# A change to a kernel

A Trainium2 kernel in raw Bass. Each change is traced through the code before it is run; then its result is given, and at the end why.

## The inputs

From the reference program:

~~~python
D_MODEL = 1024
BATCH = 1
SEQ = 512
DEPTH = 1
HEAD_DIM = 64
N_SB = 4
N_MOBA = 4
N_FOX = 4
N_DSA = 4
BRANCH_W = 4 * HEAD_DIM
N_BRANCH = 4
Q_BLOCK = 128
MOBA_BLOCK = 256
MOBA_TOPK = 3
MOBA_Q_CHUNK = 32
DSA_TOPK = 256
IDX_HEADS = 8
IDX_DIM = 32
T5_BUCKETS = 32
T5_MAX_DIST = 128
D_FF = 2816
CONV_W = 3
RMS_EPS = 1e-6
NEG_BIG = -1e30
IN_SIZES = (
    [BRANCH_W] * 3
    + [BRANCH_W] * 3
    + [BRANCH_W] * 3 + [N_FOX]
    + [BRANCH_W, HEAD_DIM, HEAD_DIM]
    + [IDX_HEADS * IDX_DIM, IDX_DIM, IDX_HEADS]
)
P_IN = int(sum(IN_SIZES))
IN_SPLITS = tuple(int(v) for v in np.cumsum(IN_SIZES)[:-1])
DEPTH_2 = 2
MIX_WIDTH = D_MODEL
N_GROUPS = 4
GROUP_WIDTH = MIX_WIDTH // N_GROUPS
EPS = 1e-6
ROPE_THETA = 10000.0
MLA_HEADS = 4
MLA_NOPE = 64
MLA_ROPE = 32
MLA_V = GROUP_WIDTH // MLA_HEADS
MLA_Q_LORA = 256
MLA_KV_LORA = 128
ATTN_BLOCK = 128
SG_HEADS = 4
SG_CHUNK = 128
SG_HALF = GROUP_WIDTH
HG_HEADS = 4
HG_KEY = 128
HG_VAL = GROUP_WIDTH // HG_HEADS
RET_QK = 64
def setup_inputs(seed=0):
    out = dict(first_inputs(seed))
    for name, value in second_inputs(seed + 1).items():
        if name != "x":
            out[name + "_2"] = value
    return out
def setup_inputs(seed=0):
    import zlib
    import numpy as np
    out = dict(_drawn_inputs(seed))
    spreads = {}
    factors = {}
    for name, (base, spread) in spreads.items():
        noise = np.random.default_rng([zlib.crc32(name.encode()), seed]).standard_normal(out[name].shape)
        drawn = base * np.exp(spread * noise) if base else spread * noise
        out[name] = __import__('jax').numpy.asarray(drawn.astype(out[name].dtype))
    for name, factor in factors.items():
        out[name] = (out[name] * factor).astype(out[name].dtype)
    return out
~~~

## The kernel

This version passes the check below. Parts that the changes do not touch are left out, as marked.

~~~python
import itertools
from contextlib import ExitStack
import numpy as np
import concourse.bass as bass
from concourse import mybir
F32 = mybir.dt.float32
F32R = mybir.dt.float32r
BF16 = mybir.dt.bfloat16
U8 = mybir.dt.uint8
I32 = mybir.dt.int32
ACT = mybir.ActivationFunctionType
ALU = mybir.AluOpType
AX = mybir.AxisListType
P = 128
S = 512
TT = S // P
# ... lines 17 to 21 left out
NH = 4
# ... lines 23 to 31 left out
MLA_D = 96
TWO_PI = 2.0 * float(np.pi)
LEVELS = [64, 32, 16, 8, 4]
QUAD, DIAGONAL = len(LEVELS), len(LEVELS) + 1
UNIT_LEVELS = len(LEVELS) + 2
# ... lines 37 to 43 left out
UNITS = NH * UNIT_LEVELS
LATENT = 100
A_ROWS = dict(mix=0, ffn=8, fin1=16, fin2=24, conv_b=32)
# ... lines 47 to 109 left out
def level_masks():
    p = np.arange(P)
    lev = [(p[None, :] // m % 2 == 1) & (p[:, None] // m == p[None, :] // m - 1) for m in LEVELS]
# ... lines 113 to 145 left out
    def up(self, *what):
        self.n += self.unit
        if what:
            self.same(*what)
        return self.sem, self.unit
# ... lines 151 to 154 left out
    def at(self, *what):
        known = self.book.known
        if known is None:
            return self.sem, 1
        name, n = known.marks[what]
        return self.book.sems[name], n
    def last(self):
        return self.sem, self.n
def program(nc, x, out, k, scratch, book):
# ... lines 164 to 168 left out
    levels = sb("levels", [P, UNIT_LEVELS * P], U8)
# ... lines 170 to 175 left out
    arena = sb("arena", [P, ARENA])
# ... lines 177 to 194 left out
    def C(name, rows=slice(0, P)):
# ... lines 196 to 198 left out
    def area(n, at=None):
# ... lines 200 to 237 left out
    bias = area(4096).rearrange("p (h u) -> p h u", h=8)
    latents = area(S, gates_at)
    levels_in = area(UNIT_LEVELS * P, gates_at + 2048)
    onehot = area(640, gates_at)
    pick = area(1024, gates_at + 2048 + 4096)
    def operand(at, n=DC):
# ... lines 244 to 274 left out
    hq, hS, hk = chunks(area(2048), 4), chunks(area(2048), 4), chunks(area(2048), 4)
# ... lines 276 to 287 left out
    hE = chunks(area(1024, rw_at))
    qd, off = area(512, scratch_at), area(768)
    kd, kv3 = area(512), area(384)
    dend = area(8)
    hn = chunks(area(1024))
    hT = chunks(area(1024))
# ... lines 294 to 296 left out
    assert hT.shape == gnt.shape
# ... lines 298 to 304 left out
    qh = [hq[:, 0, :], hq[:, 1, :], hq[:, 2, :], hS[:, 0, :]]
    kh = [hk[:, 0, :], hk[:, 1, :], hk[:, 2, :], hS[:, 1, :]]
    mv = [a.rearrange("p (i d) -> p i d", i=2) for a in (hS[:, 2, :], ckv)]
    gnr = [hS[:, 3, :], hq[:, 3, :]]
# ... lines 309 to 326 left out
    V = Engine(book, book.sems["vector_done"], "vector_done")
    A = Engine(book, book.sems["scalar_done"], "scalar_done")
# ... lines 329 to 344 left out
    def _(sp):
# ... lines 346 to 433 left out
        up = k["w_up"][0]
        ffn(up[:, 0:FF], up[:, FF:2 * FF], k["w_down"][0])
        for l in range(LAYERS):
# ... lines 437 to 441 left out
            def tables(n):
                if n == 2:
                    sp.wait_ge(*Q.at("added", "c", DC - 1))
                    load(pos_i.bitcast(I32), k["positions_2"].to_broadcast([P, S]), "pos")
# ... lines 446 to 491 left out
    def _(pool):
        for n in range(book.known.pieces if book.known else 4):
# ... lines 494 to 499 left out
            for q in range(4):
                c = slice(q * PIECE // 4, (q + 1) * PIECE // 4)
                ins = pool.tensor_tensor(wl[:, s, c], raw[:, s, c], wh[:, s, c].bitcast(F32), ALU.subtract)
            ins.then_inc(split, 1)
    @block.tensor
    def _(pe):
# ... lines 506 to 520 left out
        def products(psum, cols, rhs, wait=True, middle=None):
# ... lines 522 to 544 left out
        def fm_steps(key, rhs, ready, order, wide, late):
# ... lines 546 to 552 left out
            for at, end, b in steps:
# ... lines 554 to 557 left out
                for i in order[at:end]:
# ... lines 559 to 561 left out
                    c = slice(i * P, i * P + P)
# ... lines 563 to 578 left out
        def token_major(s, rhs, cols, both_parts=None, middle=None):
            last = len(rhs) - 1
            for tiles in ((0, 2), (1, 3)):
                out = {i: bank[2 * s + i // 2][:, i % 2 * 256:i % 2 * 256 + 256] for i in tiles}
                for i in tiles:
                    t = slice(i * P, i * P + P)
# ... lines 585 to 627 left out
        def grains_tm(key, rhs, ring=2):
# ... lines 629 to 633 left out
            for tiles in ((0, 2), (1, 3)):
                for i in tiles:
                    t = slice(i * P, i * P + P)
# ... lines 637 to 741 left out
        def first_slab(key):
            s = slab_start(key)
            o = [bank[2 * s][:, :], bank[2 * s + 1][:, :]]
            def first(b, i):
                c = slice(i * P, i * P + P)
# ... lines 747 to 854 left out
        def gate_or_branch(what, b, g=0, n=0, middle=None):
            if what == "gate":
                gemm_half(("gate", b, g), xk, n, middle=middle)
            elif what == "table":
# ... lines 859 to 908 left out
        for b in range(6):
# ... lines 910 to 912 left out
            for m in range(4):
                r = slice(32 * m, 32 * m + 32)
# ... lines 915 to 921 left out
        def later(v, middle):
            if v in BEHIND:
                gate_or_branch(*BEHIND[v], middle=middle)
            elif middle:
# ... lines 926 to 940 left out
        def ffn(tag, rhs, after, far, between=lambda q, kk: None):
# ... lines 942 to 948 left out
            for q in range(4):
                s = slab_start((tag, "d", q), True)
                for kk in range(FC // 2):
# ... lines 952 to 989 left out
                    elif done or (q, kk) == (3, 1):
# ... lines 991 to 994 left out
        for l in range(LAYERS):
# ... lines 996 to 1008 left out
            def key_rotation():
                s = slab_start(("rot", 2, l))
                pe.wait_ge(*T.at("evac", "ckv", l))
                pe.matmul(bank[2 * s][:, :], C("swap32", slice(64, 96)), kpe, start=True, stop=True)\
# ... lines 1013 to 1061 left out
            def spatial_biases():
                pe.wait_ge(*T.at("ret_prefix", l))
                hs = C("headsel", slice(0, NH)).rearrange("p (c q) -> p c q", c=2)
# ... lines 1065 to 1092 left out
            def level(n):
                hh, lv = divmod(n, UNIT_LEVELS)
                j = hh * DIAGONAL + lv
                o = SC[n % 2]
                if lv < DIAGONAL:
                    pe.wait_ge(*T.at("lvl_k", hh, lv, l))
# ... lines 1099 to 1111 left out
            def off_blocks(hh, part):
# ... lines 1113 to 1118 left out
                blocks = [(1, kd[:, 0:P]), (2, kd[:, P:2 * P]), (3, kd[:, 2 * P:3 * P]), (2, kvs[:, 0, :]),
# ... lines 1120 to 1127 left out
            def recurrence_out(hh):
# ... lines 1129 to 1136 left out
                for lv in (2, UNIT_LEVELS - 1):
                    pe.wait_ge(*T.at("lvl_used", hh * UNIT_LEVELS + lv, l))
# ... lines 1139 to 1148 left out
            for n in range(UNITS):
                now[0] = n
                hh, lv = divmod(n, UNIT_LEVELS)
# ... lines 1152 to 1164 left out
                fill(2 if n % 2 == 0 and n < 3 * UNIT_LEVELS else 1)
# ... lines 1166 to 1177 left out
            def score_mla(o, hh, i):
                if hh < 2 and i == 0:
                    pe.wait_ge(*T.at("lvl_used", UNITS - 2 + hh, l))
                qk(o, qh[hh][0:MLA_D, :], kh[hh][0:MLA_D, :], i)
                return diagonal(o, i, "causal")
            def chunk(i):
                return slice(i * P, i * P + P)
# ... lines 1185 to 1316 left out
    def _(act):
        def copy_pair(key, dst, scale=1.0, f=ACT.Copy):
            s = evac_start(key)
            for b in range(2):
                ins = act.activation(dst[b], bank[2 * s + b][:, :], f, scale=scale)
# ... lines 1322 to 1327 left out
        def first_parts(tag, src, dst, ready="xn", begin=0, scale=1.0):
            for i, a in enumerate(src):
# ... lines 1330 to 1333 left out
                act.activation(dst[:, i, :], a, ACT.Copy, scale=scale).then_inc(*A.up("xh", tag, i))
        def normed_input(tag, after, c, gain, dst, first_gain=None):
            act.wait_ge(*A.at("added", after, c))
            act.activation(dst[:, c, :], h[:, c, :], ACT.Copy, scale=gain[:, c:c + 1]).then_inc(*A.up("xh", tag, c))
            square(tag, c)
            if first_gain is not None:
                act.activation(sq2[:, c % 2, :], h[:, c, :], ACT.Square, scale=first_gain[:, c:c + 1])\
                    .then_inc(*A.up("sq", tag, 1, c))
        def square(tag, c):
            if c >= 2:
                act.wait_ge(*A.at("summed", tag, max(c - 2, 1)))
# ... lines 1345 to 1353 left out
        def root(psum, *what, log=nrm[:, 0, :], y=nrm[:, 1, :]):
            ln_exp()
            act.wait_ge(*A.at(*what))
            act.activation(log, psum, ACT.Ln, bias=eps[:, 0:1]).then_inc(*A.up())
            act.wait_ge(*A.last())
            act.activation(y, log, ACT.Exp, scale=-0.5).then_inc(*A.up("rt", *what[1:]))
# ... lines 1360 to 1362 left out
        def attention(tag, between, begun=None):
            def expo(u):
# ... lines 1365 to 1368 left out
                act.activation(lprob[:, u % 2, 0:n], SC[u % 2][:, 0:n], ACT.Exp, bias=stat[:, u % 2, 1:2],
# ... lines 1370 to 1385 left out
        def attentions(tags, between):
            m = NH * TT
            def expo(v):
# ... lines 1389 to 1392 left out
                act.activation(a, a, other_table(ACT.Exp), bias=stat[:, u % 2, 1:2], accum_out=stat[:, u % 2, 2:3])\
# ... lines 1394 to 1416 left out
        def gate_on(b, g, dst):
# ... lines 1418 to 1420 left out
            for c in range(2):
                act.activation(dst[:, c, :], bank[2 * s + c][:, :], other_table(ACT.Tanh), scale=0.5)\
                    .then_inc(*A.up(*(("evac", "gate", b, g) if c else ())))
        def decay_table(hh):
            s = evac_start(("fxt", hh))
            act.wait_ge(*A.at("score_used", "mb", 2 * TT * (hh // 2) + 2 * TT - 2 + hh % 2))
            act.activation(bias[:, hh, :], bank[2 * s][:, :], ACT.Copy).then_inc(*A.up("evac", "fxt", hh))
# ... lines 1428 to 1444 left out
        def stick_breaking():
            def soft3(u):
# ... lines 1447 to 1453 left out
                act.activation(a, a, ACT.Exp, scale=-1.0).then_inc(*A.up())
                act.wait_ge(*A.last())
                act.activation(a, a, ACT.Ln, bias=1.0).then_inc(*A.up("soft", u))
            ln_exp()
            soft3(0)
            for u in range(NH * TT):
# ... lines 1460 to 1463 left out
                act.activation(prob[:, u % 2, 0:n], prob[:, u % 2, 0:n], ACT.Exp).then_inc(*A.up("prob", "sb", u))
# ... lines 1465 to 1479 left out
        for j in range(4):
            c = slice(j * 2 * P, j * 2 * P + 2 * P)
# ... lines 1482 to 1486 left out
        for c in range(DC):
            act.wait_ge(*A.at("x_turned", c))
            act.activation(gained[c][0], bank[4 + c % 4][:, :], ACT.Copy, scale=pcol[:, c:c + 1])\
# ... lines 1490 to 1510 left out
        def first_values():
# ... lines 1512 to 1515 left out
            for i in range(TT):
                act.activation(sbv[:, i, :], bank[2 * s + i // 2][:, i % 2 * 256:i % 2 * 256 + 256], ACT.Copy,
                               scale=rcol[:, i:i + 1]).then_inc(*A.up(*(("evac", "sbv") if i == TT - 1 else ())))
# ... lines 1519 to 1521 left out
            act.dma_start(bias, toeplitz).then_inc(*spills.up("bias"))
# ... lines 1523 to 1535 left out
        act.activation(a, a, ACT.Exp, scale=-1.0).then_inc(*A.up())
        act.wait_ge(*A.last())
        act.activation(a, a, ACT.Ln, bias=1.0).then_inc(*A.up("zsoft"))
        def later(v):
# ... lines 1540 to 1542 left out
                gate_on(b, g, gates[:, g % 2 * 2:, :] if b < 3 else late_gates[:, 2 * g:, :])
            if done and done[0] == "table":
                decay_table(done[1])
            if v == 35:
                act.wait_ge(*A.at("lb_in"))
                act.activation(nrm[:, 2, 0:8], nrm[:, 2, 0:8], ACT.Exp).then_inc(*A.up("lb_exp"))
        attentions(("mb", "fx", "ds"), later)
        later(3 * NH * TT)
        def lgain(l, name):
            return lcol[:, l * L_NROWS + L_ROWS[name]:]
        def ffn(tag, after, far, between=lambda n: None):
            root(PT[:, :], "ms", after, 0)
            if after == "fin1":
                root(total[:, 1, :], "second", after, 1)
            for n in range(FC):
                t = tg[:, n % 2, :]
                act.wait_ge(*A.at("scaled_gate", tag, n))
                act.activation(t, t, other_table(ACT.Silu)).then_inc(*A.up("silu", tag, n))
                act.wait_ge(*A.at("product", tag, n))
                act.activation(hidden_at(n, far)[0], t, ACT.Copy).then_inc(*A.up("hh", tag, n))
                between(n)
        def conv_ffn():
            root(PT[:, :], "ms", "ffn", 0)
            for n in range(FC):
                for a in range(2):
                    ch, at = n + a * FC, n % 2 * 2 + a
                    act.wait_ge(*A.at("padded", n, a))
                    act.activation(conv[:, at, :], padded[:, at, 0:S], ACT.Identity, scale=convw[:, 0, ch:ch + 1],
                                   bias=pcol[:, A_ROWS["conv_b"] + ch:A_ROWS["conv_b"] + ch + 1])\
                        .then_inc(*A.up("tap", n, a))
                g = conv[:, n % 2 * 2, :]
                act.wait_ge(*A.at("conv", n, 0))
                act.activation(g, g, other_table(ACT.Gelu)).then_inc(*A.up("gelu", n))
                act.wait_ge(*A.at("product", "c", n))
                act.activation(hidden_at(n, False)[0], g, ACT.Copy).then_inc(*A.up("hh", "c", n))
        def sincos(n):
            if n in range(6, 10):
                act.wait_ge(*A.at("angle", n - 6))
                act.activation(rope[:, n - 6, :], rope[:, n - 6, :], other_table(ACT.Sin)).then_inc(*A.up("sin", n - 6))
        first_parts("out", [mixed[:, i, :] for i in range(2)], mh, "mixed", scale=0.5)
        gate_on(3, 3, late_gates[:, 6:, :])
        first_parts("out", [mixed[:, i, :] for i in range(DC)], mh, "mixed", 2, 0.5)
        for c in range(DC):
            normed_input("ffn", "out", c, pcol[:, A_ROWS["ffn"]:], xh)
        conv_ffn()
        for c in range(DC):
            normed_input("fin1", "c", c, gains2, xh, pcol[:, A_ROWS["fin1"]:])
        for l in range(LAYERS):
            ffn(f"f{l}", "fin1" if l == 0 else f"f1{l}", False, sincos if l == 0 else lambda n: None)
            for c in range(DC):
                normed_input(f"lm{l}", f"f{l}", c, lgain(l, "mix"), xh)
            root(PT[:, :], "ms", f"lm{l}", 0)
            def sigmoids(j):
                act.wait_ge(*A.at("evac", "hf", j, l))
                for i in (2 * j, 2 * j + 1):
                    act.activation(hS[:, i, :], hS[:, i, :], other_table(ACT.Sigmoid)).then_inc(*A.up("sigmoid", i, l))
            def keys(j):
                act.wait_ge(*A.last())
                for i in (2 * j, 2 * j + 1):
                    act.activation(hk[:, i, :], hS[:, i, :], ACT.Identity, scale=lbs[:, l, 2, i:i + 1],
                                   bias=lbs[:, l, 1, i:i + 1]).then_inc(*A.up("hk", i, l))
            def logs(j):
                for i in (2 * j, 2 * j + 1):
                    act.wait_ge(*A.at("forget", i, l))
# ... lines 1607 to 1614 stand in the diff
            def rows_in(name, dst, f=ACT.Copy):
                s = evac_start((name, l))
                for i in range(TT):
                    act.activation(dst[:, i, :], bank[2 * s + i // 2][:, i % 2 * 256:i % 2 * 256 + 256], f,
                                   scale=rcol[:, i:i + 1]).then_inc(*A.up(*(("evac", name, l) if i == TT - 1 else ())))
            def level_copy(n):
                hh, lv = divmod(n, UNIT_LEVELS)
                act.wait_ge(*A.at("lvl", n, l))
                m = LEVELS[lv]
                src = SC[n % 2][:, :].rearrange("p (i t) -> p i t", i=TT)
                dst = scT[:, hh % 2, :].rearrange("p (i t) -> p i t", i=TT)
                if lv == 0 and hh >= 2:
                    act.wait_ge(*A.at("hg_pv", hh - 2, l))
                starts = range(0, P, 2 * m)
                for a in starts:
                    ins = act.activation(dst[a:a + m, :, a + m:a + 2 * m], src[a:a + m, :, a + m:a + 2 * m], ACT.Copy)
                    ins.then_inc(*A.up(*(("lvl_used", n, l) if a == starts[-1] else ())))
            def latent_in(n):
                if done_at["uq", 0, l] == n:
                    s = evac_start(("uq", 0, l))
                    act.wait_ge(*A.at("lvl", 3 * UNIT_LEVELS - 1, l))
                    for hh in range(NH):
                        ins = act.activation(qh[hh][0:HD, :], bank[2 * s + hh // 2][hh % 2 * HD:hh % 2 * HD + HD, :],
                                             ACT.Copy, scale=MLA_D ** -0.5)
                        ins.then_inc(*A.up(*(("evac", "uq", 0, l) if hh == 3 else ())))
                if done_at["rot", 0, l] == n:
                    s = evac_start(("rot", 0, l))
                    for hh in range(NH):
                        ins = act.activation(qh[hh][HD:MLA_D, :], bank[2 * s][32 * hh:32 * hh + 32, :], ACT.Copy,
                                             scale=MLA_D ** -0.5)
                        ins.then_inc(*A.up(*(("evac", "rot", 0, l) if hh == 3 else ())))
                if done_at["uk", l] == n:
                    s = evac_start(("uk", l))
                    for hh in range(NH):
                        ins = act.activation(kh[hh][0:HD, :], bank[2 * s + hh // 2][hh % 2 * HD:hh % 2 * HD + HD, :],
                                             ACT.Copy)
                        ins.then_inc(*A.up(*(("evac", "uk", l) if hh == 3 else ())))
                if done_at["uv", l] == n:
                    copy_pair(("uv", l), [a.rearrange("p i d -> p (i d)") for a in mv])
            def group_square(tag, c, dst, src):
                act.activation(dst, src, ACT.Square).then_inc(*A.up("gsq", tag, c, l))
            sigmoids(0)
            ln_exp()
            keys(0)
            logs(0)
            act.wait_ge(*A.at("rcol", l))
            act.activation(rcol[:, :], PT[:, 0:TT], ACT.Copy).then_inc(*A.up("rcol_in", l))
            sigmoids(1)
            ln_exp()
            keys(1)
            head_exps(0)
            act.wait_ge(*A.at("rcol_in", l))
            def carried_keys(hh):
                act.wait_ge(*A.at("kd", hh, l))
                kvs = kv3.rearrange("p (c t) -> p c t", c=3)
                for c, src, end in ((0, kd[:, 0:P], 1), (1, kd[:, P:2 * P], 2), (2, kvs[:, 0, :], 2)):
                    if c == 2:
                        act.wait_ge(*A.last())
                    act.activation(kvs[:, c, :], src, ACT.Copy, scale=dend[:, end:end + 1])\
                        .then_inc(*A.up(*(("kv3", hh, l) if c == 2 else ())))
            def exps(n):
                hh, lv = divmod(n, UNIT_LEVELS)
                j = hh * DIAGONAL + lv
                if lv == QUAD:
                    act.wait_ge(*A.at("lvl_d", hh, lv, l))
                    act.wait_ge(*A.at("lvl", n - 2, l))
# ... lines 1681 to 1687 stand in the diff
            carried_keys(0)
            for n in range(UNITS):
                hh, lv = divmod(n, UNIT_LEVELS)
                if n + 1 < UNITS:
                    exps(n + 1)
                if lv == DIAGONAL and hh < NH - 1:
                    carried_keys(hh + 1)
                if n == 3 * UNIT_LEVELS + 2:
                    act.wait_ge(*A.at("evac", "rot", 2, l))
                    act.wait_ge(*A.at("lvl", 3 * UNIT_LEVELS - 1, l))
                    for i in range(NH):
                        act.activation(kh[i][64:96, :], kpe, ACT.Copy)\
                            .then_inc(*A.up(*(("k_rot", l) if i == NH - 1 else ())))
                if lv in (1, 2, 3):
                    level_copy(n - 1)
                if lv in (2, 4):
                    act.wait_ge(*A.at("off", hh, lv // 4, l))
                    if lv == 2 and hh:
                        act.wait_ge(*A.at("hg_pv", hh - 1, l))
                    a, b = (0, 512) if lv == 2 else (512, 768)
                    act.activation(off[:, a:b], PT[:, 0:b - a], ACT.Copy).then_inc(*A.up("offs", hh, lv // 4, l))
                if lv == 4 and hh < NH - 1:
                    head_exps(hh + 1)
                if n == 1:
                    logs(1)
                if n == 2:
                    act.wait_ge(*A.at("evac", "ckv", l))
                    for i, t in enumerate((gnt[:, 1, :], qtmp)):
                        act.activation(t, cq[:, i, :], ACT.Square).then_inc(*A.up("sq", f"q{l}", i))
                    act.activation(gnt[:, 0, :], ckv, ACT.Square).then_inc(*A.up("sq", f"kv{l}", 0))
                if n == 4:
                    root(OB[:, :], "ms", f"q{l}")
                if n == 7:
                    root(OB[:, :], "ms", f"kv{l}", log=hn[:, 0, :], y=hn[:, 1, :])
                if n == 15:
                    first_parts(f"q{l}", two(cq), op_hi)
                if n == 16:
                    first_parts(f"kv{l}", [ckv], op_hi[:, 2:, :])
                if done_at["hi", l] == n - 1:
                    rows_in("hi", hi)
                if done_at["rv", l] == n - 1:
                    rows_in("rv", rv)
                latent_in(n - 1)
                if (hh, lv) == (2, 3):
                    act.wait_ge(*A.at("hg_pv", 1, l))
                    act.activation(hn[:, 0, :], OB[:, :], ACT.Copy).then_inc(*A.up("gin", "h", 0, l))
                    act.wait_ge(*A.last())
                    group_square("h", 0, gnt[:, 0, :], hn[:, 0, :])
                if (hh, lv) == (2, 6):
                    root(PT[:, :], "gms", "h", 0, l)
            latent_in(UNITS - 1)
            def begun():
                act.wait_ge(*A.at("hg_pv", 3, l))
                act.activation(hn[:, 1, :], OB[:, :], ACT.Copy).then_inc(*A.up("gin", "h", 1, l))
                act.wait_ge(*A.last())
                group_square("h", 1, gnt[:, 0, :], hn[:, 1, :])
            def gelu_or_silu(name, dst, f):
                act.wait_ge(*A.at("evac", name, l))
                for c in range(2):
                    act.activation(dst[:, c, :], dst[:, c, :], f).then_inc(*A.up(*((name, l) if c else ())))
            def lout_first(i):
                src = (cq, zu, hgate, rgate)[i // 2][:, i % 2, :]
                act.activation(lout_operand(i)[0], src, ACT.Copy).then_inc(*A.up("xh", f"lout{l}", i))
            def between(u):
                if u == 0:
# ... lines 1753 to 1761 left out
                if u == 1:
                    for c in range(2):
                        act.wait_ge(*A.at("ret_turned", c, l))
                        for hh in (2 * c, 2 * c + 1):
# ... lines 1766 to 1768 left out
                            act.activation(views[0], views[1], ACT.Copy, scale=R("key", hh, 1))\
# ... lines 1770 to 1782 left out
                if u == 8:
                    act.wait_ge(*A.at("sgvar", l))
                    act.activation(sgst[:, :, 3], sgst[:, :, 1], ACT.Ln, bias=eps[:, 0:1]).then_inc(*A.up())
                    act.wait_ge(*A.last())
                    act.activation(sgst[:, :, 3], sgst[:, :, 3], ACT.Exp, scale=-0.5).then_inc(*A.up("sgroot", l))
# ... lines 1788 to 1821 left out
            def gate_half(j, c):
# ... lines 1823 to 1835 left out
                act.activation(scaled[:, c % 4, :], h[:, c, :], ACT.Copy,
                               scale=pcol[:, A_ROWS["fin2"] + c:A_ROWS["fin2"] + c + 1]).then_inc(*A.up("scaled", c))
# ... lines 1838 to 1848 left out
        act.activation(a, bank[2 * pair_of["gate", f"p{LAYERS - 1}", 3]][:, 0:TT], ACT.Ln, bias=eps[:, 0:1]).then_inc(*A.up())
        act.wait_ge(*A.last())
        act.activation(nrm[:, 1, 0:TT], a, ACT.Exp, scale=-0.5).then_inc(*A.up("rt", "fin"))
# ... lines 1852 to 1854 left out
        for i in (2, 3):
            act.activation(outrow[:, i, :], outrow[:, i, :], ACT.Copy, scale=nrm[:, 1, i:i + 1])\
                .then_inc(*A.up("out_ready", i))
    @block.vector
    def _(v):
# ... lines 1860 to 1862 left out
        def last():
            v.wait_ge(*V.last())
        def tt(out, a, b, op, *what):
            v.tensor_tensor(out, a, b, op).then_inc(*V.up(*what))
# ... lines 1867 to 1899 left out
        def rest(tag, i, src, first, dst):
            v.wait_ge(*V.at("xh", tag, i))
            tt(dst, src, first.bitcast(F32), ALU.subtract, "xl", tag, i)
# ... lines 1903 to 1928 left out
        def attentions(runs, emptied, between):
            m = NH * TT
            def peak(w):
# ... lines 1932 to 1938 left out
                if w == 0:
                    v.wait_ge(*V.at("bias"))
# ... lines 1941 to 1960 left out
            for w in range(len(runs) * m):
# ... lines 1962 to 1968 left out
                elif w + 1 < len(runs) * m:
# ... lines 1970 to 1974 left out
        def branch_rest(b):
            for c in range(2):
                at = b % 2 * 2 + c
                v.wait_ge(*V.at("branch_first", b, c))
                tt(op_lo[:, at, :], attn[:, c, :], op_hi[:, at, :].bitcast(F32), ALU.subtract,
# ... lines 1980 to 2000 left out
        for c in range(DC):
            v.wait_ge(*V.at("xh", "gained", c))
            stt(gained[c][1], bank[4 + c % 4][:, :], pcol[:, c:c + 1], gained[c][0].bitcast(F32), ALU.mult,
                ALU.subtract, "xl", "gained", c)
# ... lines 2005 to 2012 left out
        def first_out(key, dst, scale):
            s = evac_start(key)
            for b in range(2):
                stt(dst[:, b, :], bank[2 * s + b][:, :], scale, r, ALU.mult, ALU.mult, *(("evac", *key) if b else ()))
# ... lines 2017 to 2034 left out
        def lower_bounds():
# ... lines 2036 to 2039 left out
            tt(e0, a0, lb_max, ALU.subtract)
            tt(e1, a1, lb_max, ALU.subtract, "lb_in")
# ... lines 2042 to 2059 left out
            tt(lbs[:, 1, 0, :], lb_max, e0, ALU.subtract)
# ... lines 2061 to 2079 left out
        for u in range(NH * TT):
# ... lines 2081 to 2088 left out
            v.tensor_tensor_scan(pr[:, ::-1], sp[:, ::-1], sp[:, ::-1], 0.0, ALU.add, ALU.bypass).then_inc(*V.up())
            last()
            tt(pr, z, pr, ALU.subtract, "score_used", "sb", u)
# ... lines 2092 to 2125 left out
        def decay_sums():
# ... lines 2127 to 2129 left out
            stt(z, z, 0.0, cum[0:NH, :], ALU.min, ALU.subtract)
            last()
            v.tensor_tensor_scan(cum[0:NH, :], z, z, 0.0, ALU.add, ALU.bypass).then_inc(*V.up("cum"))
        def by_distance(first):
            return lambda hh, n: bias[:, first + hh, 0:n][:, ::-1]
# ... lines 2135 to 2151 left out
        attentions((("mb", by_distance(0)), ("fx", lambda hh, n: bias[:, hh, 0:n]), ("ds", by_distance(4))), emptied, later)
        branch_rest(3)
        for g in range(DC // 2):
            gate_branch(3, g, late_gates[:, 2 * g:, :], soft)
            branch_added(3, g, soft)
            for i in (2 * g, 2 * g + 1):
                v.wait_ge(*V.at("xh", "out", i))
                stt(ml[:, i, :], mixed[:, i, :], 0.5, mh[:, i, :].bitcast(F32), ALU.mult, ALU.subtract, "xl", "out", i)
        V.same("mixed_all")
        def normed_rest(tag, c, gain, hi, lo):
            v.wait_ge(*V.at("xh", tag, c))
            last()
            stt(lo[:, c, :], h[:, c, :], gain[:, c:c + 1], hi[:, c, :].bitcast(F32), ALU.mult, ALU.subtract,
                "xl", tag, c)
        def summed(tag, c, n=0):
            part = (sq, sq2)[n]
            v.wait_ge(*V.at("sq", tag, n, c))
            if c:
                last()
                tt(total[:, n, :], part[:, 0, :] if c == 1 else total[:, n, :], part[:, c % 2, :], ALU.add,
                   *(("summed", tag, c) if n == 0 else ()))
            if c == DC - 1:
                V.same("acc", tag, n)
        def added(tag, c, psum, scale, done, *what):
            v.wait_ge(*V.at(*done))
            last()
            stt(h[:, c, :], psum, scale, h[:, c, :], ALU.mult, ALU.add, "added", tag, c)
            if what:
                V.same(*what)
        def slab_added(tag, key, scale, j):
            s = pair_of[(tag, *key, j)]
            added(tag, 2 * j, bank[2 * s][:, :], scale, ("gemm0", tag, *key, j))
            yield 2 * j
            added(tag, 2 * j + 1, bank[2 * s + 1][:, :], scale, ("gemm", tag, *key, j), "evac", tag, *key, j)
            yield 2 * j + 1
        def proj(tag, then, gain, hi, lo):
            for j in range(4):
                for c in slab_added(tag, (), 1.0, j):
                    normed_rest(then, c, gain, hi, lo)
                    summed(then, c)
        def down(tag, scale, then, gain, hi, lo, stats=1, between=lambda q: None):
            for q in range(4):
                between(q)
                for _ in slab_added(tag, ("d",), scale, q):
# ... lines 2196 to 2198 left out
                for c in (2 * q, 2 * q + 1):
                    for n in range(stats):
                        summed(then, c, n)
        def hidden_rest(tag, n, far, a):
            hi, lo = hidden_at(n, far)
            v.wait_ge(*V.at("hh", tag, n))
            tt(lo, a, hi.bitcast(F32), ALU.subtract, "hidden", tag, n)
        r = nrm[:, 1, :]
        def gated(tag, after, far, between=lambda n: None):
# ... lines 2208 to 2250 left out
                hidden_rest("c", n, False, g)
        def tables(n):
            if n in range(1, 5):
                for c in (2 * n - 2, 2 * n - 1):
                    last()
                    stt(h[:, c, :], h[:, c, :], pcol[:, A_ROWS["fin1"] + c:A_ROWS["fin1"] + c + 1], total[:, 0, :],
                        ALU.mult, ALU.mult)
            if n == 5:
                v.wait_ge(*V.at("pos"))
                v.tensor_copy(sq[:, 1, :], pos_i.bitcast(I32)).then_inc(*V.up("pos_in"))
            c1, c2 = 6.28125, 0.0019350051879882812
            c3 = TWO_PI - c1 - c2
            magic = 12582912.0
            if n in range(6, 10):
                col, turns = ((0, 0.25), (0, 0.0), (2, 0.25), (2, 0.0))[n - 6]
                a, q, x = sq[:, 0, :], nrm[:, 2, :], rope[:, n - 6, :]
                last()
                ts(a, sq[:, 1, :], C("cols")[:, col:col + 1], None, ALU.mult, None)
                last()
                ts(q, a, 1.0 / TWO_PI, turns, ALU.mult, ALU.add)
                last()
                ts(q, q, magic, None, ALU.add, None)
                last()
                ts(q, q, -magic, None, ALU.add, None)
                last()
                stt(x, q, -c1, a, ALU.mult, ALU.add)
                last()
                stt(x, q, -c2, x, ALU.mult, ALU.add)
                last()
                stt(x, q, -c3, x, ALU.mult, ALU.add)
                last()
                if turns:
                    ts(x, x, TWO_PI / 4, None, ALU.add, None)
                    last()
                ts(x, x, 3.1415925, -3.1415925, ALU.min, ALU.max, "angle", n - 6)
            if n == 12:
                for m in (1, 3):
                    v.wait_ge(*V.at("sin", m))
                    ts(rope[:, m, :], rope[:, m, :], C("cols")[:, m:m + 1], None, ALU.mult, None, "rope", m)
                v.wait_ge(*V.at("decay"))
        def lgain(l, name):
            return lcol[:, l * L_NROWS + L_ROWS[name]:]
        proj("out", "ffn", pcol[:, A_ROWS["ffn"]:], xh, xl)
        conv_up()
        down("c", 1.0, "fin1", gains2, xh, xl, 2)
        for l in range(LAYERS):
            def g(name):
                return lgain(l, name)
            gated(f"f{l}", "fin1" if l == 0 else f"f1{l}", False, tables if l == 0 else lambda n: None)
            down(f"f{l}", 0.5, f"lm{l}", g("mix"), xh, xl)
            v.memset(hQ, 0.0).then_inc(*V.up())
            v.memset(hK, 0.0).then_inc(*V.up())
            v.memset(scT, 0.0).then_inc(*V.up())
            rstd(PT[:, :], (f"lm{l}", 0), hrstd)
            def rows_out(key, dst, scale=1.0):
                s = evac_start(key)
                for b in range(2):
                    stt(dst[:, b, :], bank[2 * s + b][:, :], scale, hrstd, ALU.mult, ALU.mult)
                V.same("evac", *key)
            def forget(hh):
                f = hS[:, hh, :]
                v.wait_ge(*V.at("hk", hh, l))
                last()
                ts(f, f, lbs[:, l, 1, hh:hh + 1], lbs[:, l, 3, hh:hh + 1], ALU.mult, ALU.max, "forget", hh, l)
            def sums(hh):
# ... lines 2316 to 2327 stand in the diff
                    v.wait_ge(*V.at("off", hh - 1, 1, l))
                last()
                tt(qd, hq[:, hh, :], hT[:, 1, :], ALU.mult)
                tt(kd, hk[:, hh, :], hT[:, 0, :], ALU.mult, "kd", hh, l)
            def split(a, m):
                a = a.rearrange("p (n two m) -> p n two m", two=2, m=m)
                return a[:, :, 0, :], a[:, :, 1, :]
            def place(n):
                hh, lv = divmod(n, UNIT_LEVELS)
                return hh, lv, (hh * DIAGONAL + lv) % 2
            def distances(n):
                hh, lv, j = place(n)
                if lv == QUAD:
                    f4, d4 = (a.rearrange("p (n m) -> p n m", m=4) for a in (hS[:, hh, :], hE[:, j, :]))
                    last()
                    tt(d4, f4, f4[:, :, 1:2].to_broadcast([P, S // 4, 4]), ALU.subtract, "lvl_d", hh, lv, l)
                    return
                m = LEVELS[lv]
                early, late = split(hS[:, hh, :], m)
                e_early, e_late = split(hE[:, j, :], m)
                ref = early[:, :, m - 1:m].to_broadcast([P, S // (2 * m), m])
                last()
                tt(e_late, late, ref, ALU.subtract)
                tt(e_early, ref, early, ALU.subtract, "lvl_d", hh, lv, l)
            def scaled_pair(n):
                hh, lv, j = place(n)
                if lv == QUAD:
                    v.wait_ge(*V.at("lvl_e", hh, lv, l))
                    last()
                    tt(hQ[:, j, :], hQ[:, j, :], hq[:, hh, :], ALU.mult)
                    tt(hK[:, j, :], hK[:, j, :], hk[:, hh, :], ALU.mult, "lvl_k", hh, lv, l)
                    return
                m = LEVELS[lv]
                e_early, e_late = split(hE[:, j, :], m)
                v.wait_ge(*V.at("lvl_e", hh, lv, l))
                before = n - 2 if lv >= 2 else n - 3
                if before >= 0:
                    v.wait_ge(*V.at("lvl", before, l))
                last()
                tt(split(hQ[:, j, :], m)[1], split(hq[:, hh, :], m)[1], e_late, ALU.mult)
                tt(split(hK[:, j, :], m)[0], split(hk[:, hh, :], m)[0], e_early, ALU.mult, "lvl_k", hh, lv, l)
            def masked(n):
                hh, lv, _ = place(n)
                v.wait_ge(*V.at("lvl", n, l))
                if lv == 3:
                    v.wait_ge(*V.at("lvl_used", n - 1, l))
                if lv == 3 and hh >= 2:
                    v.wait_ge(*V.at("hg_pv", hh - 2, l))
                last()
                v.memset(stat[:, 0, 3:4], 0.0).then_inc(*V.up())
                m = levels[:, lv * P:lv * P + P][:, None, :].to_broadcast([P, TT, P])
                v.copy_predicated(scT[:, hh % 2, :].rearrange("p (i t) -> p i t", i=TT), m,
                                  SC[n % 2][:, :].rearrange("p (i t) -> p i t", i=TT)).then_inc(*V.up("lvl_used", n, l))
            def key_rotated():
                s = evac_start(("rot", 2, l))
                t0 = qtmp[64:96, :]
                last()
                tt(t0, bank[2 * s][64:96, :], rope[64:96, 3, :], ALU.mult)
                tt(kpe, kpe, rope[64:96, 2, :], ALU.mult)
                last()
                tt(kpe, kpe, t0, ALU.subtract, "evac", "rot", 2, l)
            def query_turns():
                s = evac_start(("uq", 1, l))
                tt(rqd[:, 0, :], bank[2 * s][:, :], rope[:, 2, :], ALU.mult)
                tt(rqd[:, 1, :], bank[2 * s][:, :], rope[:, 3, :], ALU.mult, "evac", "uq", 1, l)
            def recurrence_normed(c, y, t):
                rstd_last(("h", c, l), None, y, t)
                stt(hn[:, c, :], hn[:, c, :], g("hg")[:, c:c + 1], y, ALU.mult, ALU.mult, "hn", c, l)
            rows_out(("hf", 0, l), hS[:, 0:2, :])
            forget(0)
# ... lines 2398 to 2410 stand in the diff
                if n and (n - 1) % UNIT_LEVELS >= 3:
                    masked(n - 1)
                if n == 0:
                    rows_out(("cq", l), cq)
                    forget(2)
                    forget(3)
                if n == 1:
                    s = evac_start(("ckv", l))
                    tt(ckv, bank[2 * s][:, :], hrstd, ALU.mult)
                    tt(kpe, bank[2 * s + 1][64:96, :], hrstd[64:96, :], ALU.mult, "evac", "ckv", l)
                if n == 2:
                    sums(1)
                if n == 9:
# ... lines 2424 to 2431 stand in the diff
                    rstd_first(OB[:, :], (f"q{l}",))
                if n == 14:
                    rstd_last((f"q{l}",))
                    for i in range(2):
                        stt(cq[:, i, :], cq[:, i, :], g("q")[:, i:i + 1], nrm[:, 1, :], ALU.mult, ALU.mult,
                            "xn", f"q{l}", i)
                if n == 16:
                    for i in range(2):
                        rest(f"q{l}", i, cq[:, i, :], op_hi[:, i, :], op_lo[:, i, :])
                if n == 8:
                    rstd_first(OB[:, :], (f"kv{l}",), hn[:, 1, :], gnt[:, 1, :])
                if n == 15:
                    rstd_last((f"kv{l}",), None, hn[:, 1, :], gnt[:, 1, :])
                    stt(ckv, ckv, g("kv")[:, 0:1], hn[:, 1, :], ALU.mult, ALU.mult, "xn", f"kv{l}", 0)
                if n == 17:
                    rest(f"kv{l}", 0, ckv, op_hi[:, 2, :], op_lo[:, 2, :])
                if done_at["hq", 1, l] == n - 1:
                    rows_out(("hq", 1, l), hq[:, 2:4, :])
                if done_at["rq", l] == n - 1:
                    rows_out(("rq", l), rq)
                if done_at["rk", l] == n - 1:
                    rows_out(("rk", l), rk, HD ** -0.5)
                if n == 8:
                    key_rotated()
                if n - 1 == done_at["uq", 1, l]:
                    query_turns()
                if (hh, lv) == (3, 0):
                    rstd_first(PT[:, :], ("h", 0, l))
                if n == UNITS - 1:
                    masked(n)
            def ret_rotated(n0):
                for n in (n0, n0 + 1):
                    x0 = (rk, rq)[n // 2][:, n % 2, :]
                    t0 = rw[:, n % 2, :]
                    v.wait_ge(*V.at("ret_swap", n, l))
                    last()
                    tt(t0, bank[2 + n % 2][:, :], rope[:, 1, :], ALU.mult)
                    tt(x0, x0, rope[:, 0, :], ALU.mult)
                    last()
                    tt(x0, x0, t0, ALU.add, "ret_rot", n, l)
            def layer_norm(i):
                zi, st = zv[:, i, :], sgst[:, i, :]
                v.tensor_reduce(st[:, 0:1], zi, AX.X, ALU.add).then_inc(*V.up())
                last()
                ts(st[:, 0:1], st[:, 0:1], -1.0 / 256, None, ALU.mult, None)
                last()
                ts(zi, zi, st[:, 0:1], None, ALU.add, None)
                last()
                v.tensor_tensor_reduce(nrm[:, 2, 0:256], zi, zi, 1.0 / 256, 0.0, ALU.mult, ALU.add, st[:, 1:2])\
                    .then_inc(*V.up(*(("sgvar", l) if i == TT - 1 else ())))
                last()
            def gated_group(c):
                stt(gnr[1], bank[2][:, :], g("ret")[:, c:c + 1], nrm[:, 1, :], ALU.mult, ALU.mult)
                last()
                v.wait_ge(*V.at("rg", l))
                tt(rgate[:, c, :], rgate[:, c, :], gnr[1], ALU.mult, "gout", "r", c, l)
            def emptied(u):
                for name, dst in (("zu", zu), ("rg", rgate)):
                    if done_at[name, l] == LATENT + u - 1:
                        last()
                        rows_out((name, l), dst)
            def between(u):
                if u in (11, 12):
                    spatial_out(u - 11)
# ... lines 2496 to 2530 left out
                if u == 3:
                    v.wait_ge(*V.at("sgw_turned", l))
                    tt(sgwT, bank[3][:, :].rearrange("p (h t) -> p h t", h=NH),
                       C("tril")[:, None, :].to_broadcast([P, NH, P]), ALU.mult, "sgwT", l)
# ... lines 2535 to 2542 left out
                if 4 <= u < 8:
# ... lines 2544 to 2551 left out
                    tt(rw[:, w % 2, :].rearrange("p (i t) -> p i t", i=TT),
                       bank[3][:, :].rearrange("p (i t) -> p i t", i=TT),
                       R("within", w)[:, None, :].to_broadcast([P, TT, P]), ALU.mult, "ret_w", w, l)
                if u == 4:
                    for c in range(2):
                        last()
                        tt(rqd[:, c, :].rearrange("p (i t) -> p i t", i=TT),
                           rq[:, c, :].rearrange("p (i t) -> p i t", i=TT),
                           R("query", c)[:, None, :].to_broadcast([P, TT, P]), ALU.mult,
# ... lines 2561 to 2567 left out
            def spatial_out(c):
# ... lines 2569 to 2572 left out
                stt(y.rearrange("p (i t) -> p i t", i=TT), bank[3][:, :].rearrange("p (i t) -> p i t", i=TT),
                    g("sg")[:, c:c + 1], sgbb[:, c:c + 1, :].to_broadcast([P, TT, P]), ALU.mult, ALU.add,
# ... lines 2575 to 2592 left out
            def ple_in(q):
                if q == 3:
                    for n in range(2):
                        v.wait_ge(*V.at("p_first", l, n))
                        tt(op_lo[:, n, :], OB[:, :], op_hi[:, n, :].bitcast(F32), ALU.subtract, "p_split", l, n)
# ... lines 2598 to 2608 left out
            def gate_half(j, c):
# ... lines 2610 to 2620 left out
                summed(f"f1{l + 1}" if l < LAYERS - 1 else "fin", 2 * j + c)
# ... lines 2622 to 2671 left out
~~~

## The check

Each version is built for the chip and then run in the instruction-level simulator with its race detector on. The run must end, and the outputs must be finite and agree with the reference within bounds. A version can fail by a data race, a semaphore race, a deadlock, NaN or inf, wrong values, a read of memory that it has not written, or a refusal by the build. The simulator fills memory that was never written with NaN and refuses most reads of bytes that still belong to an earlier tile. The race detector takes semaphore waits and drains, with what follows from them, as order. Queue order serves between TensorE's matmuls and transposes, except in the row-tile case below; on another engine it does not order a compute instruction's write after an earlier compute instruction's read, whatever the distance. It also counts as data races, when nothing orders them, two engines on one PSUM bank and 32-partition quadrant, reads included; two matmuls from different row tiles of one tiling mode into one bank and quadrant; and two Pool instructions in which different Q7 cores both read or both write the same 16 partitions, the cores being counted from each operand's start partition. A wait on an engine's compute instruction covers its earlier compute instructions. Most reads of SBUF or PSUM bytes last written under another tensor's name are refused, padding included.

## Change 1, to the kernel above

~~~diff
--- before.py
+++ after.py
@@ -1607,8 +1607,13 @@
                     act.activation(hS[:, i, :], hS[:, i, :], ACT.Ln, bias=lbs[:, l, 0, i:i + 1])\
                         .then_inc(*A.up("logf", i, l))
             def head_exps(hh):
-                act.wait_ge(*A.at("tail", hh, l))
-                act.activation(hT[:, 0, :], hT[:, 0, :], ACT.Exp).then_inc(*A.up())
+                act.wait_ge(*A.at("summed", hh, l))
+                if hh:
+                    act.wait_ge(*A.at("kd", hh - 1, l))
+                for i in range(TT):
+                    c = slice(i * P, i * P + P)
+                    act.activation(hT[:, 0, c], hS[:, hh, c], ACT.Exp, scale=-1.0, bias=hS[:, hh, i * P + P - 1:i * P + P])\
+                        .then_inc(*A.up())
                 act.activation(hT[:, 1, :], hS[:, hh, :], ACT.Exp).then_inc(*A.up())
                 ends = hS[:, hh, :].rearrange("p (n m) -> p n m", n=TT)[:, :, P - 1]
                 act.activation(dend[:, 0:TT], ends, ACT.Exp).then_inc(*A.up("head_exp", hh, l))
@@ -1681,7 +1686,24 @@
                     act.activation(hQ[:, j % 2, :], hE[:, j % 2, :], ACT.Exp).then_inc(*A.up())
                     act.activation(hK[:, j % 2, :], hE[:, j % 2, :], ACT.Exp, scale=-1.0)\
                         .then_inc(*A.up("lvl_e", hh, lv, l))
-                if lv < QUAD:
+                if lv == 0:
+                    act.wait_ge(*A.at("summed", hh, l))
+                    if hh:
+                        act.wait_ge(*A.at("lvl_k", hh - 1, 3, l))
+                        act.wait_ge(*A.at("lvl_e", hh - 1, 0, l))
+                    m = LEVELS[0]
+                    ends = hS[:, hh, :].rearrange("p (n m) -> p n m", n=TT)[:, :, m - 1]
+                    act.activation(dend[:, TT:2 * TT], ends, ACT.Copy, scale=-1.0).then_inc(*A.up("minus_ends", hh, l))
+                    for i in range(TT):
+                        c = slice(i * P, i * P + m)
+                        act.activation(hE[:, j % 2, c], hS[:, hh, c], ACT.Exp, scale=-1.0,
+                                       bias=hS[:, hh, i * P + m - 1:i * P + m]).then_inc(*A.up())
+                    act.wait_ge(*A.at("minus_ends", hh, l))
+                    for i in range(TT):
+                        c = slice(i * P + m, i * P + P)
+                        act.activation(hE[:, j % 2, c], hS[:, hh, c], ACT.Exp, bias=dend[:, TT + i:TT + i + 1])\
+                            .then_inc(*A.up(*(("lvl_e", hh, lv, l) if i == TT - 1 else ())))
+                elif lv < QUAD:
                     act.wait_ge(*A.at("lvl_d", hh, lv, l))
                     act.activation(hE[:, j % 2, :], hE[:, j % 2, :], ACT.Exp).then_inc(*A.up("lvl_e", hh, lv, l))
             exps(0)
@@ -2316,12 +2338,8 @@
                 v.wait_ge(*V.at("logf", hh, l))
                 for i in range(TT):
                     f = hS[:, hh, i * P:i * P + P]
-                    v.tensor_tensor_scan(f, f, f, 0.0, ALU.add, ALU.bypass).then_inc(*V.up())
-            def tail(hh):
-                f4 = hS[:, hh, :].rearrange("p (n m) -> p n m", n=TT)
-                last()
-                tt(hT[:, 0, :].rearrange("p (n m) -> p n m", n=TT), f4[:, :, P - 1:P].to_broadcast([P, TT, P]), f4,
-                   ALU.subtract, "tail", hh, l)
+                    v.tensor_tensor_scan(f, f, f, 0.0, ALU.add, ALU.bypass)\
+                        .then_inc(*V.up(*(("summed", hh, l) if i == TT - 1 else ())))
             def carried(hh):
                 v.wait_ge(*V.at("head_exp", hh, l))
                 if hh:
@@ -2398,13 +2416,11 @@
             forget(1)
             rows_out(("hq", 0, l), hq[:, 0:2, :])
             sums(0)
-            tail(0)
-            distances(0)
             rows_out(("hf", 1, l), hS[:, 2:4, :])
             carried(0)
             for n in range(UNITS):
                 hh, lv = divmod(n, UNIT_LEVELS)
-                if n + 1 < UNITS and (n + 1) % UNIT_LEVELS < DIAGONAL:
+                if n + 1 < UNITS and 0 < (n + 1) % UNIT_LEVELS < DIAGONAL:
                     distances(n + 1)
                 if lv < DIAGONAL:
                     scaled_pair(n)
@@ -2424,8 +2440,6 @@
                     sums(2)
                 if n == 11:
                     sums(3)
-                if lv == 3 and hh < NH - 1:
-                    tail(hh + 1)
                 if lv == 5 and hh < NH - 1:
                     carried(hh + 1)
                 if n == 5:
~~~

### Trace

1. Hunks in order.
   - `head_exps`: the wait on "tail" becomes "summed", plus "kd" of hh-1. Four biased Exps write `hT[:, 0, c]` straight from `hS`.
   - `exps`, lv == 0: new branch. It waits on "summed", `("lvl_k", hh - 1, 3, l)` and `("lvl_e", hh - 1, 0, l)`, writes `dend[:, 4:8]`, then writes `hE[:, j % 2]` in eight pieces.
   - `sums`: the last scan gets the mark "summed", and `tail` is deleted.
   - Vector prologue: `tail(0)` and `distances(0)` go.
   - Vector loop: `distances` is skipped at lv 0, and `tail(hh + 1)` at lv 3 goes.

2. Arithmetic of `head_exps`. The old form was exp(f[127] - f). The new form is scale -1.0 with bias `hS[:, hh, i*P+127]`, which gives exp(-f + f[127]). The Trainium skill's page on ScalarE gives `func(scale * in + bias)` with a [128,1] pointer bias. The columns are 127, 255, 383 and 511, one per tile. Values and shapes agree.

3. Order of `head_exps`. Does the new writer of `hT` wait for its readers? The readers are in `carried(hh-1)`: `tt(qd, ..., hT[:, 1, :])`, then `tt(kd, ..., hT[:, 0, :], ..., "kd", hh, l)`. The mark sits on the later one, so it covers both. The source `hS[:, hh]` is complete at "summed", the fourth scan. For hh = 1 the call is at scalar trip 4, with `sums(1)` at vector trip 2 and `kd 0` in the prologue, so nothing cycles. For hh = 3 the call is at trip 18 and `sums(3)` is at trip 11. `carried` still waits on "head_exp". This place is sound.

4. Mark names. Could "summed" with (hh, l) meet `summed(tag, c)`? Those marks carry string tags, and these carry an integer second item, so the keys differ. No printed line waits on "tail" any longer. For lv 0, "lvl_d" is waited on only in the `elif lv < QUAD` branch, which lv 0 no longer reaches. No wait is orphaned.

5. Arithmetic of the lv 0 branch. m = 64. The early half is exp(-f + f[63]), matching the old `ref - early`. The late half is exp(f - f[63]), with the negated value taken from `dend[:, TT + i]`. `dend = area(8)`, so columns 4 to 7 exist. `minus_ends` is written before the wait on its own mark, so the bias pointer is not stale. The early slice is i*128 to i*128+64 and the late slice is the rest, so all 512 columns are covered. The split views in `scaled_pair` match.

6. `dend[:, 4:8]` between heads. The old bias reads belong to the lv 0 Exps of hh-1, whose last one carries ("lvl_e", hh-1, 0). The new wait names exactly that. `head_exps` writes only `dend[:, 0:TT]`. `carried_keys` reads `dend[:, end:end + 1]` with end 1 or 2. These are disjoint from columns 4 to 7.

7. Slots of `hE`. With `LEVELS` of length 5, QUAD = 5, DIAGONAL = 6 and UNIT_LEVELS = 7, j = 6*hh + lv. For hh = 0, lv 0..5 take slots 0,1,0,1,0,1. For hh = 1, lv 0 has j = 6, slot 0. The previous user of slot 0 is therefore lv 4 of head 0, and lv 3 used slot 1. The last reader of slot 0 is vector `scaled_pair(4)`: `tt(split(hQ...)[1], ..., e_late, ...)` and `tt(split(hK...)[0], ..., e_early, ..., "lvl_k", hh, lv, l)`, with mark ("lvl_k", 0, 4). The new branch waits on ("lvl_k", 0, 3), one level too early. Is level 4 covered by another wait?

8. Vector order around it:
   - trip 3: `distances(4)`, then `scaled_pair(3)`, mark lvl_k 3;
   - trip 4: `distances(5)`, mark lvl_d 5, then `scaled_pair(4)`, mark lvl_k 4;
   - trip 5: `scaled_pair(5)`, `masked(4)`, `carried(1)`.

   Scalar order:
   - trip 3: `exps(4)`;
   - trip 4: `exps(5)`, waiting on lvl_d 5 and `("lvl", n - 2)`, which is lvl 3; then off(0, 1), then `head_exps(1)` on summed 1 and kd 0; then `root` on "ms" of q;
   - trip 5: `exps(6)` does nothing, because lv 6 is neither QUAD nor below it;
   - trip 6: `exps(7)`, the new branch, runs before `carried_keys(1)`.

   lvl_d 5 precedes `scaled_pair(4)`. lvl 3 needs only lvl_k 3, so the new wait adds nothing to it. summed 1 is from vector trip 2 and kd 0 is older still. The wait on kd 1, which would cover level 4, comes after `exps(7)`.

9. The removed order. The old lv 0 path had vector `distances(7)` write slot 0 at trip 6 after `last()`, behind `scaled_pair(4)` on the same engine. The scalar engine then waited on lvl_d. Deleting that distance pass removed this order, and the lvl_k wait is the only thing visibly put in its place.

10. Remaining cover: off(hh, 1) at scalar trip lv 4. It would help only if the tensor engine issues `off_blocks(hh, 1)` after `level` of lv 4, which waits on lvl_k 4. The tensor loop lines are left out. Other scalar work consumes tensor results one trip late: `level_copy(n - 1)`, `latent_in(n - 1)` and `done_at[...] == n - 1`. That suggests off part 1 belongs to tensor trip 3, behind lvl_k 3 only. The "ms" of q at n == 4 would likewise fit trip 3 or earlier. Conditional `rows_in` calls could cover one head by chance, but the same pair recurs at `exps(14)` and `exps(21)`. At `exps(14)` the printed trips 12 and 13 add no fixed wait.

11. Later users of slot 0. `distances(9)` writes it at vector trip 8, after `scaled_pair(7)`, which waited on the new lvl_e. The lv 1 slot is 1, last read by `scaled_pair(5)` on the vector engine itself, and `last()` stands before the write. The first head's `hE` write follows summed 0, hence all earlier vector work. These close.

12. Weighing. Values, shapes, `dend` and `hT` hold, and no cycle appears. What remains is the scalar write of `hE[:, 0]` for head hh against the vector read of the same bytes in `scaled_pair` of level 4 of head hh-1. The wait names level 3, whose slot is the other one. Unless the unseen placement of off part 1 covers it, nothing orders the pair. The forecast is a data race on `hE`, first met at `exps(7)`.

Verdict before the run: it fails with a data race (chance of passing: 24 in 100).

### Result

The version failed with a data race.

~~~text
RaceCondition: Single-core race (core 0)
WRITE(arena) without proper synchronization with prior op READ(arena) which is DVE instruction #1034, but this WRITE is only synchronized with DVE instructions through #1033.
Prior Instruction I-26645 : DVE TensorTensor wait:S[vector_done]>=985 out=[dt.float32@arena_set+1540:[[26920, 128], [8, 64], [1, 4]]] in=[dt.float32@arena_set+3588:[[26920, 128], [8, 64], [1, 4]], dt.float32@arena_set+15876:[[26920, 128], [8, 64], [1, 4]]] op=AluOpType.mult  update:S[vector_done]++1
Current Instruction I-23050 : ACT Activation out=[dt.float32@arena_set+15872:[[26920, 128], [1, 64]]] in=[dt.float32@arena_set+6144:[[26920, 128], [1, 64]], dt.float32@arena_set+6207:[[26920, 128], [1, 1]], -1, 0] func=ActivationFunctionType.Exp  update:S[scalar_done]++1
~~~

## Trying a fix

Steps 7, 8 and 12 found it: DVE #1034 is `scaled_pair(4)`'s `hQ` product, reading `hE` slot 0 at 15876; the ACT write at 15872 is the first piece of `exps(7)`. Cover stops at #1033. The wait must name level 4, whose mark covers both products.

~~~diff
--- before.py
+++ after.py
@@ -1690,5 +1690,5 @@
                     act.wait_ge(*A.at("summed", hh, l))
                     if hh:
-                        act.wait_ge(*A.at("lvl_k", hh - 1, 3, l))
+                        act.wait_ge(*A.at("lvl_k", hh - 1, 4, l))
                         act.wait_ge(*A.at("lvl_e", hh - 1, 0, l))
                     m = LEVELS[0]
~~~

Slot 0 was last read by level 4 of the earlier head, so its "lvl_k" mark orders every later write, at heads 1, 2 and 3 alike. No cycle shows: `scaled_pair(4)` needs "lvl_e" 4, made at scalar trip 3, and "lvl" 2, while the new wait stands at trip 6. Counts of instructions and space stay unchanged. The remaining risk is a second race hidden behind this one, in left-out lines that share `hE` or `hT` storage. Chance of passing: 89 in 100.

The patched version passed the check.

The patched version passed (it was not run on a chip), which confirms level 4's mark as the missing order; this cures the fault. It adds no order beyond that slot's last VectorE reads. ScalarE may no longer refill `hE` slot 0 before they finish, and the change otherwise stays whole. The printed code shows no other place to mend: the one line serves heads 1, 2 and 3. The pass does not prove the unchanged hunks one by one.

## Why change 1 failed

The deciding rule is the code's slot arithmetic: a write into a reused slot has to wait for the last read of that same slot. The Trainium skill's architecture overview says that the engines run in parallel and that unsynchronised access to one memory is a real hazard. Before the change, `distances` filled level 0 on VectorE after `last()`, behind those reads. A chip could overwrite `hE` before it is read; whether its timing exposes this was not run.

The trace in hindsight. Steps 7 and 8 decided it: slot 0 belongs to level 4, and the order that reaches ScalarE stops at "lvl_d" of QUAD, just before `scaled_pair(4)`.

Step 11 is false in "last read by `scaled_pair(5)` on the vector engine itself". At QUAD that function touches `hQ`, `hq`, `hK` and `hk`, not `hE`. The last readers of slot 1 are the two ScalarE Exps, the second of which carries "lvl_e". The place still closes, since `scaled_pair(5)` waits on ("lvl_e", hh, 5) before `distances(8)` is issued.

Step 10 rested on left-out tensor lines and guessed that off part 1 precedes level 4. The message settles that no wait covered this pair. The patched version's pass agrees with the closures on `dend` and `hT` and with the missing cycle.

To carry over. When filling a rotating buffer moves from the engine that also reads it to another engine, compute which earlier unit last used the same slot, and check that some wait before the new write covers that unit's last read, across the wrap from one head to the next.
